# A change to a kernel

A Trainium2 kernel in raw Bass. Each change is traced through the code before it is run; then its result is given, and at the end why.

## The inputs

From the reference program:

~~~python
D_MODEL = 1024
BATCH = 1
SEQ = 512
DEPTH = 1
DEC_BATCH = 1
DEC_SEQ = 64
PAST_LEN = 512
CHUNK = 64
SSM_WIDTH = D_MODEL
SSM_GROUP = 16
SSM_GROUPS = SSM_WIDTH // SSM_GROUP
SSM_STATE = 64
N_HEADS = 16
HEAD_DIM = 64
N_KV_HEADS = 4
Q_PER_KV = N_HEADS // N_KV_HEADS
ATT_WIDTH = N_HEADS * HEAD_DIM
KV_WIDTH = N_KV_HEADS * HEAD_DIM
WINDOW = 128
WIN_CHUNKS = WINDOW // CHUNK
N_MEM = 256
X_HEADS = 4
X_HEAD_DIM = D_MODEL // X_HEADS
X_WIDTH = X_HEADS * X_HEAD_DIM
D_FF = 4 * D_MODEL
EPS = 1e-6
NEG_INF = -1e30
OFF_Q = SSM_WIDTH
OFF_K = OFF_Q + ATT_WIDTH
OFF_V = OFF_K + KV_WIDTH
OFF_GS = OFF_V + KV_WIDTH
OFF_GA = OFF_GS + D_MODEL
IN_WIDTH = OFF_GA + D_MODEL
kernel_name = "hybrid_s5_swa_streaming_step"
~~~

The reference program's inputs, by name, type and shape:

~~~text
x_prompt: float32 [1, 512, 1024]
x_sample: float32 [1, 64, 1024]
mem_prompt: float32 [1, 256, 1024]
cache_win_k: float32 [1, 1, 128, 4, 64]
cache_win_v: float32 [1, 1, 128, 4, 64]
state_ssm_re: float32 [1, 1, 64, 64]
state_ssm_im: float32 [1, 1, 64, 64]
cache_mem_k: float32 [1, 1, 256, 4, 256]
cache_mem_v: float32 [1, 1, 256, 4, 256]
norm_mix_pre: float32 [1, 1024]
norm_mix_post: float32 [1, 1024]
w_in: float32 [1, 1024, 4608]
ssm_a_re: float32 [1, 64, 64]
ssm_a_im: float32 [1, 64, 64]
ssm_log_dt: float32 [1, 64]
ssm_b_re: float32 [1, 64, 64, 16]
ssm_b_im: float32 [1, 64, 64, 16]
ssm_c_re: float32 [1, 64, 16, 64]
ssm_c_im: float32 [1, 64, 16, 64]
ssm_d: float32 [1, 1024]
w_glu: float32 [1, 1024, 1024]
attn_sinks: float32 [1, 16]
p_ssm: float32 [1, 1024, 1024]
p_att: float32 [1, 1024, 1024]
w_out: float32 [1, 1024, 1024]
norm_x_pre: float32 [1, 1024]
norm_x_post: float32 [1, 1024]
norm_mem: float32 [1, 1024]
w_xq: float32 [1, 1024, 1024]
w_xk: float32 [1, 1024, 1024]
w_xv: float32 [1, 1024, 1024]
w_xo: float32 [1, 1024, 1024]
norm_ff_pre: float32 [1, 1024]
norm_ff_post: float32 [1, 1024]
w_ff1: float32 [1, 1024, 4096]
w_ff2: float32 [1, 4096, 1024]
~~~

## The kernel

This version passes the check below. Parts that the changes do not touch are left out, as marked.

~~~python
import math
from contextlib import ExitStack
import concourse.bass as bass
from concourse import mybir
F32 = mybir.dt.float32
F32R = mybir.dt.float32r
I32 = mybir.dt.int32
ACT = mybir.ActivationFunctionType
ALU = mybir.AluOpType
AX = mybir.AxisListType
P = 128
D = 1024
KT = D // P
TP, TS = 512, 64
TT = TP + TS
HT = TT // 2
EPS = 1e-6
NMEM = 256
# ... lines 19 to 25 left out
PB = 4
# ... lines 27 to 31 left out
T_Z, T_PATT, T_GLU, T_PSSM, T_WOUT = 0, 36, 44, 52, 60
T_XK, T_XV, T_XQ, T_XO, T_FF = 68, 76, 84, 92, 100
QUARTERS = 4
T_END = T_FF + 16 * QUARTERS
AHEAD = 3
SSM_SLABS = {m: list(range(12 + 3 * m, 15 + 3 * m)) for m in range(8)}
G_MIX_PRE, G_MIX_POST, G_X_PRE, G_X_POST, G_MEM, G_FF_PRE, G_FF_POST, G_D = range(8)
# ... lines 39 to 42 left out
        self.eng, self.sem, self.base, self.k, self.i, self.per = eng, sem, 0, 0, None, 0
# ... lines 44 to 54 left out
def build(nc, a):
    ds = bass.ds
    ctx = ExitStack()
    with ctx:
        def at(off, name, shape, dt=F32):
            with ExitStack() as s:
                if off:
                    s.enter_context(nc.sbuf_tensor(f"below_{name}", [P, off // 4], F32))
                return s.enter_context(nc.sbuf_tensor(name, shape, dt))
        X0 = 5120
        A0 = X0 + KT * TT * 4
        W0 = A0 + 2 * KT * TT * 4
        N0 = W0 + 10 * KT * P * 4
        Z0 = N0 + 5 * TT * 4
        S0 = Z0 + 20 * TT * 4
        ident = at(0, "ident", [P, P])
        ones = at(512, "ones", [P, P])
        gains = at(1024, "gains", [P, 64])
        eps = at(1280, "eps", [P, 1])
# ... lines 74 to 85 left out
        memss = at(3840, "memss", [P, 8])
        mxw = at(3872, "mxw", [P, 8])
        xss = at(3904, "xss", [P, 3, 8])
# ... lines 89 to 95 stand in the diff
        wraw = [at(W0 + s * 4096, f"wraw{s}", [P, KT, P]) for s in range(2)]
        wH = [at(W0 + (2 + s) * 4096, f"wH{s}", [P, KT, P], F32R) for s in range(4)]
        wL = [at(W0 + (6 + s) * 4096, f"wL{s}", [P, KT, P], F32R) for s in range(4)]
        sq = at(N0, "sq", [P, 2, TT])
        raw = at(N0 + 2 * TT * 4, "raw", [P, 2, TT])
        acc = at(N0 + 4 * TT * 4, "acc", [P, TT])
        z = at(Z0, "z", [P, 20, TT])
        Q0 = Z0 + 8 * TT * 4
        q4 = at(Q0, "q4", [P, 4, TT // CH, 2 * CH])
        K0 = Z0 + 16 * TT * 4
# ... lines 106 to 112 left out
        def nxt(name, shape, dt=F32):
# ... lines 114 to 152 left out
        bias = nxt("bias", [P, 8, 192])
# ... lines 154 to 167 left out
        bH = at(S0, "bH", [P, KT, TT], F32R)
        bL = at(S0 + KT * TT * 4, "bL", [P, KT, TT], F32R)
# ... lines 170 to 174 left out
        memr = at(S0 + 46080, "memr", [P, D])
        rs = at(S0 + 50176, "rs", [P, TT])
        memn = at(N0 + 2 * TT * 4, "memn", [P, D])
        mk = at(S0, "mk", [P, 2, D])
        mv = at(S0 + 8192, "mv", [P, 2, D])
# ... lines 180 to 197 stand in the diff
        sp_ = ctx.enter_context(nc.psum_tensor("sp", [P, 4, 512], F32))
        x_copy = nc.dram_tensor("x_scratch", (P, KT * TT), F32).ap()
        gates = nc.dram_tensor("gates_scratch", (16, P, TT), F32).ap()
# ... lines 201 to 207 left out
        def sem(name):
            return ctx.enter_context(nc.semaphore(name))
# ... lines 210 to 218 left out
        w_loaded = [sem(f"w_loaded{s}") for s in range(2)]
# ... lines 220 to 225 left out
        smv_loaded = sem("smv_loaded")
        stored = sem("stored")
        state_stored = sem("state_stored")
        mem_stored = sem("mem_stored")
        wh_done = sem("wh_done")
        wl_done = sem("wl_done")
        gemm_done = sem("gemm_done")
        evac_act = sem("evac_act")
        evac_dve = sem("evac_dve")
        in_h = sem("in_h")
        in_l = sem("in_l")
# ... lines 237 to 256 left out
        rs_ready = sem("rs_ready")
# ... lines 258 to 314 left out
        xpt_cp = sem("xpt_cp")
        xo_ps = sem("xo_ps")
        ca_h = sem("ca_h")
# ... lines 318 to 323 stand in the diff
        yh_ready = sem("yh_ready")
        xtok_ps = sem("xtok_ps")
        xtok_cp = sem("xtok_cp")
        unit_ps = sem("unit_ps")
        ff2_evac = sem("ff2_evac")
# ... lines 329 to 336 left out
        w_of = {n: a[n][0].rearrange("(k p) c -> p k c", p=P)
                for n in ("w_in", "p_att", "w_glu", "p_ssm", "w_out", "w_xk", "w_xv", "w_xq", "w_xo", "w_ff1")}
        w_ff2 = a["w_ff2"][0].rearrange("(k p) c -> p k c", p=P)
        tok = [(i * P, min(P, TT - i * P)) for i in range(5)]
# ... lines 341 to 358 stand in the diff
        XD = {1: 0, 3: 8, 5: 16}
        SUM_BANK = {1: 0, 2: 0, 3: 2, 4: 2, 5: 2}
# ... lines 361 to 363 left out
        def _(sp):
            def load_w(t, s, src):
                if not isinstance(t, int) or t >= 2:
                    sp.wait_ge(wl_done, t - 1)
                sp.dma_start(wraw[s][:], src).then_inc(w_loaded[s], 16)
            for i, (t0, n) in enumerate(tok):
                src = a["x_prompt"][0, t0:t0 + n, :] if i < 4 else a["x_sample"][0]
                sp.dma_start(xin[0:n, i, :], src).then_inc(x_loaded[i], 16)
# ... lines 372 to 376 left out
            for i, name in enumerate(("ssm_a_re", "ssm_a_im", None, "state_ssm_re", "state_ssm_im")):
                if name:
                    src = a[name][0] if len(a[name].shape) == 3 else a[name][0, 0]
# ... lines 380 to 393 left out
            with sp.Fori(5, 18) as i:
                for j in range(2):
                    load_w(2 * i + j, j, w_of["w_in"][:, :, ds(256 * i + j * P, P)])
# ... lines 397 to 403 stand in the diff
                            for s in range(2):
                                sp.wait_ge(gate_stored[s], 16 * 8)
# ... lines 406 to 415 left out
                    if (t0 == T_PSSM and j >= 6) or (t0 == T_WOUT and j < 2):
                        n = (6 + j if t0 == T_PSSM else 14 + j)
                        sp.wait_ge(gsig_ready, n - 1)
                        sp.dma_start(gate[:, n % 2], gates[n - 8]).then_inc(gate_loaded[n % 2], 16)
                    if t0 == T_WOUT and j in (0, 3):
                        i = j // 3
# ... lines 422 to 433 stand in the diff
                    load_w(T_FF + 16 * q + j, j % 2, w_of["w_ff1"][:, :, 1024 * q + j * P:1024 * q + (j + 1) * P])
                for j in range(8):
                    c, i = j // 4, j % 4
                    t = T_FF + 8 + 16 * q + j
                    sp.wait_ge(wl_done, t - 1)
                    sp.dma_start(wraw[j % 2][:].rearrange("p (k a) c -> p k (a c)", k=2),
                                 w_ff2[:, 8 * q + 2 * i:8 * q + 2 * i + 2, 512 * c:512 * c + 512]).then_inc(w_loaded[j % 2], 16)
            for u in range(4):
                if u == 3:
                    sp.wait_ge(yh_ready, 1)
                    sp.dma_start(a["y_sample"][0], oh[0:TS].rearrange("p c x -> p (c x)")).then_inc(stored, 16)
                sp.wait_ge(y_ready, u + 1)
                sp.dma_start(a["y_prompt"][0][u * P:(u + 1) * P, :], oT[:, u, :]).then_inc(stored, 16)
# ... lines 447 to 450 left out
        def _(pool):
# ... lines 452 to 547 left out
            def add_square(n, k):
                pool.wait_ge(sq_ready, SQUARES[n] + k + 1)
                g.tensor_tensor(acc[:], acc[:], sq[:, k % 2], ALU.add).then_inc(sq_used, 1)
                pool.wait_ge(sq_used, ADDS[n] + k)
            def add_x(first, k):
                pool.wait_ge(x_part, first + k + 1)
                g.tensor_tensor(x[:, k, :], x[:, k, :], raw[:, k % 2, :], ALU.add).then_inc(x_done, 1)
            for k in range(1, KT):
                add_square(1, k)
            pool.wait_ge(x_back, 16)
            for k in range(KT):
                add_x(0, k)
# ... lines 560 to 569 stand in the diff
                else:
                    pool.wait_ge(ff2_evac, 37 + u)
                g.tensor_tensor(o_tile(u, c), o_tile(u, 0) if c == 0 else s_tile(u), gff[:, 512 * c:512 * c + 512], ALU.mult) \
                 .then_inc(gained, 1)
            pool.wait_ge(gff_loaded, 16)
            for c in range(2):
                for u in range(4):
                    gain(u, c)
# ... lines 578 to 584 stand in the diff
            s_ = nc.scalar
            def split_h(t, j):
                w, s = j % 2, j % 4
                act.wait_ge(w_loaded[w], 8 * (t - w) + 16)
                if not isinstance(t, int) or t >= 4:
                    act.wait_ge(gemm_done, t - 3)
                s_.activation(wH[s][:], wraw[w][:], ACT.Copy).then_inc(wh_done, 1)
            def result(j):
                return gp[:, 2 * (j % 2):2 * (j % 2) + 2, 0:HT]
            def halves(ap):
                return ap.rearrange("p (h c) -> p h c", h=2)
            act.dma_start(gmix[:], a["norm_mix_pre"][0].partition_broadcast(P)).then_inc(gmix_loaded, 16)
# ... lines 597 to 606 left out
            def row_h(i):
                t0, n = tok[i]
# ... lines 609 to 624 left out
            def square(n, src, k):
                if k == 0:
                    if n > 1:
                        act.wait_ge(sum_ps, n - 1)
                    s_.activation(acc[:], src, ACT.Square).then_inc(sq_ready, 1)
                else:
                    if k > 2:
                        act.wait_ge(sq_used, ADDS[n] + k - 2)
                    s_.activation(sq[:, k % 2], src, ACT.Square).then_inc(sq_ready, 1)
            def square_for_pe(src, k):
                if k >= 2:
                    act.wait_ge(x4_used, k - 1)
                s_.activation(sq[:, k % 2], src, ACT.Square).then_inc(sq_ready, 1)
            def root(n):
                act.wait_ge(sum_ps, n)
                s_.activation(rms[0:TG, 0, 0:NTG], sp_[0:TG, SUM_BANK[n], HT:HT + NTG], ACT.Sqrt, bias=eps[0:TG, 0:1], scale=1.0 / D) \
                  .then_inc(root_ready, 1)
            def keep_rstd(n, i):
                act.wait_ge(rstd_ps, n)
                s_.activation(halves(rs[:]), sp_[:, 0:2, 0:HT], ACT.Copy).then_inc(rs_ready, 1)
            def cut_x(gain, k):
                s_.activation(aH[:, k, :], x[:, k, :], ACT.Copy, scale=gains[:, 8 * gain + k:8 * gain + k + 1]).then_inc(in_h, 1)
# ... lines 647 to 875 left out
            def evac_mem(t, j):
# ... lines 877 to 879 left out
                dst = mkT[:, j, :] if t < T_XV else mvT[:, j % 2, :]
                s_.activation(dst, gp[:, 2 * (j % 2), 0:NMEM], ACT.Copy).then_inc(evac_act, 1)
            for j in range(16):
# ... lines 883 to 885 left out
                if 2 <= j < 2 + KT:
                    act.wait_ge(x_done, j - 1)
# ... lines 888 to 891 left out
                if j == 14:
                    keep_rstd(2, 1)
            for i in range(4):
                act.wait_ge(smk_ps, i + 1)
                s_.activation(smkT[:, 2 * i:2 * i + 2, :],
                              sp_[:, 2 + i % 2, :].rearrange("p (k c) -> p k c", k=2), ACT.Copy).then_inc(smk_cp, 1)
# ... lines 898 to 905 stand in the diff
                if i >= 2:
                    act.wait_ge(xpt_ps, 2 * i - 2)
                for h in range(4):
                    last = s_.activation(pc[i % 2][0:n, h, :], gp[0:n, 2 * (i % 2) + h // 2, (h % 2) * NMEM:(h % 2 + 1) * NMEM],
                                         ACT.Exp, bias=negm[0:n, i % 2, h:h + 1], scale=1.0 / 16,
                                         accum_out=den[0:n, i % 2, h:h + 1])
                last.then_inc(xp_ready, 1)
            def cross_out(i):
                t0, n = tok[i]
# ... lines 915 to 917 left out
                s_.activation(ptc[:, 0:2, :, 0:n].rearrange("p h m q -> p (h m) q"),
                              sp_[:, 0, :].rearrange("p (i q) -> p i q", i=4)[:, :, 0:n], ACT.Copy).then_inc(xpt_cp, 1)
                act.wait_ge(xpt_ps, 2 * i + 2)
                s_.activation(ptc[:, 2:4, :, 0:n].rearrange("p h m q -> p (h m) q"),
                              sp_[:, 1, :].rearrange("p (i q) -> p i q", i=4)[:, :, 0:n], ACT.Copy).then_inc(xpt_cp, 1)
# ... lines 923 to 948 stand in the diff
                                     accum_out=tst[:, c, u:u + 1])
# ... lines 950 to 975 stand in the diff
                        split_h(t + AHEAD, j + AHEAD)
            for u in range(4):
# ... lines 978 to 987 left out
        def _(dve):
            seq = Chain(dve, dve_seq)
            v = nc.vector
            def split_l(t, j):
                w, s = j % 2, j % 4
                dve.wait_ge(wh_done, t + 1)
                v.tensor_tensor(wL[s][:], wraw[w][:], wH[s][:], ALU.subtract).then_inc(wl_done, 1)
            def result(j):
                return gp[:, 2 * (j % 2):2 * (j % 2) + 2, 0:HT]
            def halves(ap):
                return ap.rearrange("p (h c) -> p h c", h=2)
# ... lines 999 to 1042 left out
            def inverse(n):
                dve.wait_ge(root_ready, n)
                v.reciprocal(rms[0:TG, 1, 0:NTG], rms[0:TG, 0, 0:NTG]).then_inc(rinv_ready, 1)
# ... lines 1046 to 1048 left out
            def cut_x(gain, k):
                n_in[0] += 1
                dve.wait_ge(in_h, n_in[0])
                v.scalar_tensor_tensor(aL[:, k, :], x[:, k, :], gains[:, 8 * gain + k:8 * gain + k + 1], aH[:, k, :],
                                       ALU.mult, ALU.subtract).then_inc(in_l, 1)
# ... lines 1054 to 1059 left out
            def post_norm_with_pool(n, gain, pre, between=None):
                inverse(n)
                dve.wait_ge(rstd_ps, n)
                for k in range(KT):
                    if k >= 2:
                        dve.wait_ge(x_done, XD[n] + k - 1)
                    scaled(n, gain, k).then_inc(x_part, 1)
                    if between:
                        between(k)
                    if k:
                        cut_x(pre, k - 1)
                cut_x(pre, KT - 1)
# ... lines 1072 to 1337 left out
            for i in range(5):
                if i < 4:
                    cross_norm(i + 1)
                if i < 3:
                    cross_max(i + 2)
# ... lines 1343 to 1359 stand in the diff
                u = UNITS[n]
                if n < 4:
                    dve.wait_ge(unit_ps, 8 * q + 4 * c + n + 1)
                else:
                    dve.wait_ge(gemm_done, T_FF + 16 * q + 8 + 4 * c + 4)
                dst = s_tile(u) if q == 3 and c == 1 else o_tile(u, c)
                if q == 0:
                    v.tensor_copy(dst, FF2_BANK[c][u]).then_inc(ff2_evac, 1)
                else:
                    v.tensor_tensor(dst, o_tile(u, c), FF2_BANK[c][u], ALU.add).then_inc(ff2_evac, 1)
            def finish_unit(u, roots):
                dve.wait_ge(root5_ready, roots)
                if u == "h":
                    seq(v.reciprocal(tst[0:TS, 4, 4:5], tst[0:TS, 3, 4:5]))
                    v.scalar_tensor_tensor(oh[0:TS], sp_[0:TS, 2:4, :], tst[0:TS, 4, 4:5],
                                           gff[0:TS].rearrange("p (c x) -> p c x", c=2), ALU.mult, ALU.mult).then_inc(th_ready, 1)
                else:
                    seq(v.reciprocal(tst[:, 4, u:u + 1], tst[:, 3, u:u + 1]))
# ... lines 1378 to 1395 stand in the diff
                for j in range(8):
                    t = T_FF + 8 + 16 * q + j
                    if q < QUARTERS - 1 or j + AHEAD < 8:
                        split_l(t + AHEAD, j + AHEAD)
# ... lines 1400 to 1404 left out
            v.tensor_scalar(tst[0:TS, 2, 4:5], tst[0:TS, 0, 4:5], 1.0 / D, EPS, ALU.mult, ALU.add).then_inc(bias5_ready, 1)
# ... lines 1406 to 1416 left out
        def _(pe):
            mm = nc.tensor.matmul
            tr = nc.tensor.transpose
            def gemm(t, j, xh, xl, free, ready=None, cols=((0, HT), (HT, HT)), middle=None):
                pe.wait_ge(wl_done, t + 1)
                if free is not None:
                    pe.wait_ge(*free)
                s, b = j % 4, 2 * (j % 2)
                for k in range(KT):
                    if middle and k == KT // 2:
                        middle()
                    if ready is not None:
                        pe.wait_ge(in_l, ready + k + 1)
                    for w, y in ((wH[s], xh), (wH[s], xl), (wL[s], xh)):
                        for h, (c0, n) in enumerate(cols):
                            last = mm(gp[:, b + h, 0:n], w[:, k, :], y[:, k, c0:c0 + n],
                                      start=(k == 0 and w is wH[s] and y is xh),
                                      stop=(k == KT - 1 and w is wL[s]))
                last.then_inc(gemm_done, 1)
# ... lines 1436 to 1464 left out
            def sums(n):
                pe.wait_ge(sq_used, ADDS[n] + KT - 1)
                for i in range(NTG):
                    last = mm(sp_[0:TG, SUM_BANK[n], HT + i:HT + i + 1], acc[:, i * TG:(i + 1) * TG], ones[:, 0:1], start=True, stop=True)
                last.then_inc(sum_ps, 1)
            def sum_on_pe(n, k):
                pe.wait_ge(sq_ready, SQUARES[n] + k + 1)
                for i in range(NTG):
                    last = mm(sp_[0:TG, SUM_BANK[n], HT + i:HT + i + 1], sq[:, k % 2, i * TG:(i + 1) * TG], ones[:, 0:1],
                              start=(k == 0 and i == 0), stop=(k == KT - 1 and i == NTG - 1), skip_group_check=True)
                last.then_inc(x4_used, 1) if k < KT - 1 else last.then_inc(sum_ps, 1)
            def spread(n):
                pe.wait_ge(rinv_ready, n)
                for i in range(NTG):
                    last = mm(sp_[:, i // 3, (i % 3) * TG:(i % 3 + 1) * TG], rms[0:TG, 1, i:i + 1].broadcast_to([TG, P]),
                              ident[0:TG, 0:TG], start=True, stop=True)
                last.then_inc(rstd_ps, 1)
# ... lines 1482 to 1712 left out
            for j in range(8):
                free = (evac_dve, 16 + j - 1) if j < 2 else (evac_act, ACT_BEFORE[T_WOUT] + j - 1)
# ... lines 1715 to 1717 left out
            def kv_turn(i):
# ... lines 1719 to 1721 left out
                src = mkT[:, i, :] if i < 8 else mvT[:, i % 2, :]
# ... lines 1723 to 1735 left out
            for i in range(4):
# ... lines 1737 to 1740 left out
                for k in range(2):
                    for m in range(2):
# ... lines 1743 to 1751 stand in the diff
                if i < 2:
                    pe.wait_ge(evac_dve, DVE_BEFORE[T_XO])
                else:
                    pe.wait_ge(xp_ready, i - 1)
                for h in range(4):
                    for d in range(2):
                        last = mm(gp[0:n, 2 * (i % 2) + h // 2, (h % 2) * NMEM:(h % 2 + 1) * NMEM],
                                  xq[:, 2 * h + d, t0:t0 + n], keys[:, 2 * h + d, :], start=(d == 0), stop=(d == 1))
                last.then_inc(xs_ps, 1)
# ... lines 1761 to 1766 stand in the diff
                        pe.wait_ge(xpt_cp, 2 * i - 1 + half)
                    for h in range(2):
                        for m in range(2):
                            last = tr(sp_[:, half, (2 * h + m) * P:(2 * h + m) * P + n],
# ... lines 1771 to 1775 left out
                if i:
                    pe.wait_ge(ca_l, i)
                for k in range(KT):
                    for m in range(2):
                        last = mm(sp_[:, 2 + k // 4, (k % 4) * P:(k % 4) * P + n], vals[:, m, k * P:(k + 1) * P],
# ... lines 1781 to 1845 stand in the diff
                pe.wait_ge(fold_ready, 1)
                pe.wait_ge(ff2_evac, 35 if c == 0 else 36)
                mm(sp_[0:TS, 2 + c, :], fold[:, 0:TS], oh[:, 0, :] if c == 0 else s1h[:], start=True, stop=True).then_inc(fold_ps, 1)
            def ff2(q, c):
                if c == 0:
# ... lines 1851 to 1857 stand in the diff
                for i in range(4):
                    t = T_FF + 16 * q + 8 + 4 * c + i
                    s = (4 * c + i) % 4
                    pe.wait_ge(wl_done, t + 1)
                    order = [(kk, n) for kk in range(2) for n in range(5)] if i < 3 else [(kk, n) for n in range(5) for kk in range(2)]
                    for kk, n in order:
                        k, u = 2 * i + kk, UNITS[n]
                        if q == 3 and (c, i, n, kk) in ((1, 1, 0, 0), (1, 3, 4, 0)):
# ... lines 1866 to 1879 stand in the diff
                    last.then_inc(gemm_done, 1)
            for q in range(QUARTERS):
# ... lines 1882 to 1904 left out
    for name, shape in _OUTS:
# ... lines 1906 to 1909 left out
~~~

## The check

Each version is built for the chip and then run in the instruction-level simulator with its race detector on. The run must end, and the outputs must be finite and agree with the reference within bounds. A version can fail by a data race, a semaphore race, a deadlock, NaN or inf, wrong values, a read of memory that it has not written, or a refusal by the build. The simulator fills memory that was never written with NaN and refuses most reads of bytes that still belong to an earlier tile.

## Change 1, to the kernel above

~~~diff
--- before.py
+++ after.py
@@ -89,7 +89,8 @@
         rms = at(4032, "rms", [P, 2, 8])
         magic = at(4096, "magic", [P, 2])
         tst = at(4128, "tst", [P, 6, 5])
-        fold = at(4352, "fold", [P, P])
+        nst = at(4256, "nst", [P, 8, 5])
+        fold = at(4608, "fold", [P, P])
         x = at(X0, "x", [P, KT, TT])
         aH = at(A0, "aH", [P, KT, TT], F32R)
         aL = at(A0 + KT * TT * 4, "aL", [P, KT, TT], F32R)
@@ -180,18 +181,24 @@
         mkT = at(S0 + 16384, "mkT", [P, KT, NMEM])
         smk = at(S0 + 24576, "smk", [P, 2, D])
         mvT = at(S0 + 32768, "mvT", [P, 2, NMEM])
-        smkT = at(Q0, "smkT", [P, KT, NMEM])
-        smv = at(Q0 + 8192, "smv", [P, 2, D])
+        smkT = at(K0, "smkT", [P, KT, NMEM])
+        smv = at(N0, "smv", [P, 2, D])
         xq = at(Z0, "xq", [P, KT, TT])
         pc = [at(S0 + 32768 + b * 4096, f"pc{b}", [P, 4, NMEM]) for b in range(2)]
         ptc = at(S0 + 40960, "ptc", [P, 4, 2, P])
         oT = at(Z0, "oT", [P, 4, D])
-        oh = at(Z0 + 4 * D * 4, "oh", [P, 2, 512])
-        xT = at(Z0 + 5 * D * 4, "xT", [P, 5, D])
-        gff = at(S0 + 36864, "gff", [P, D])
-        fH = at(S0, "fH", [P, KT, TT + TS], F32R)
-        fL = at(S0 + KT * (TT + TS) * 4, "fL", [P, KT, TP], F32R)
-        dump = at(A0, "dump", [P, 10, 512])
+        xT = at(Q0, "xT", [P, 4, D])
+        oh = at(S0 + 40960, "oh", [P, 2, 512])
+        xh = at(S0 + 46080, "xh", [P, D])
+        fH = at(A0, "fH", [P, KT, TT + TS], F32R)
+        fL = at(A0 + KT * (TT + TS) * 4, "fL", [P, KT, TP], F32R)
+        g3 = at(X0, "g3", [P, D])
+        g4 = at(X0 + 4096, "g4", [P, D])
+        gff = at(X0 + 8192, "gff", [P, D])
+        ndump = at(X0 + 12288, "ndump", [P, D])
+        h0s = at(N0, "h0s", [P, 512])
+        h1s = at(N0 + 2048, "h1s", [P, 512])
+        dump = at(S0, "dump", [P, 10, 512])
         s1 = at(N0, "s1", [P, 4, 512])
         s1h = at(N0 + 8192, "s1h", [P, 512])
         gp = ctx.enter_context(nc.psum_tensor("gp", [P, 4, 512], F32))
@@ -318,6 +325,21 @@
         ca_l = sem("ca_l")
         x_done = sem("x_done")
         gff_loaded = sem("gff_loaded")
+        g3_loaded = sem("g3_loaded")
+        g4_loaded = sem("g4_loaded")
+        xo_unit = sem("xo_unit")
+        og_ready = sem("og_ready")
+        hc_ready = sem("hc_ready")
+        ss0_ready = sem("ss0_ready")
+        ss1_ready = sem("ss1_ready")
+        r3_ready = sem("r3_ready")
+        x2_ready = sem("x2_ready")
+        ss4_ready = sem("ss4_ready")
+        r4_ready = sem("r4_ready")
+        xnr_ready = sem("xnr_ready")
+        rows_ps = sem("rows_ps")
+        bh_done = sem("bh_done")
+        bl_done = sem("bl_done")
         fold_ready = sem("fold_ready")
         fold_ps = sem("fold_ps")
         th_ready = sem("th_ready")
@@ -341,18 +363,35 @@
         UNITS = ("h", 0, 1, 2, 3)
         FF2_BANK = ({"h": gp[:, 0, :], 0: sp_[:, 0, :], 1: sp_[:, 1, :], 2: sp_[:, 2, :], 3: sp_[:, 3, :]},
                     {"h": gp[:, 0, :], 0: gp[:, 1, :], 1: gp[:, 2, :], 2: gp[:, 3, :], 3: sp_[:, 0, :]})
-        FF1_PAIR = [["g0", "g1", "s", "g0", "g1", "s", "g0", "g1"]] + [["s", "g0", "g1", "s", "g0", "g1", "s", "g1"]] * 3
+        ROWS = (0, 1, "h", 2, 3)
+        XO_BANK = ({"h": gp[:, 0, :], 0: gp[:, 1, :], 1: gp[:, 2, :], 2: gp[:, 3, :], 3: sp_[:, 0, :]},
+                   {0: sp_[:, 1, :], 1: sp_[:, 2, :], "h": gp[:, 0, :], 2: sp_[:, 3, :], 3: gp[:, 1, :]})
+        ROW_BANKS = {0: sp_[:, 0:2], 1: sp_[:, 2:4], "h": sp_[:, 0:2], 2: sp_[:, 2:4], 3: sp_[:, 0:2]}
+        FF1_PAIR = [[None, None, None, None, "g0", "g1", "s", "g1"]] + [["s", "g0", "g1", "s", "g0", "g1", "s", "g1"]] * 3
         PAIR = {"g0": gp[:, 0:2], "g1": gp[:, 2:4], "s": sp_[:, 2:4]}
-        X_TILES = {(0, 4): 0, (1, 2): 1, (1, 5): 2, (2, 2): 3, (2, 5): "h"}
+        def xo_done(c, u):
+            if u == "h" and c < 2:
+                return (fold_ps, c + 1)
+            order = UNITS if c == 0 else ROWS
+            n = order.index(u)
+            return (xo_unit, 4 * c + n + 1) if n < 4 else (gemm_done, T_XO + 4 * c + 4)
+        def x_row(u):
+            return xh[0:TS] if u == "h" else xT[:, u, :]
+        def o_row(u):
+            return oh[0:TS].rearrange("p c x -> p (c x)") if u == "h" else oT[:, u, :]
+        def stat(i, u):
+            return nst[0:TS, i, 4:5] if u == "h" else nst[:, i, u:u + 1]
+        def row_tokens(u):
+            return (TP, TS) if u == "h" else (u * P, P)
         def o_tile(u, c):
             return oh[:, c, :] if u == "h" else oT[:, u, 512 * c:512 * c + 512]
         def s_tile(u):
             return s1h[:] if u == "h" else s1[:, u, :]
         row_ps = [sp_[:, 0:2], sp_[:, 2:4], gp[:, 2:4], sp_[:, 0:2], sp_[:, 2:4]]
-        IN_X0, IN_ATT, IN_Y, IN_Y2, IN_MIX, IN_X1, IN_X2, IN_FF = (8 * n for n in range(8))
+        IN_X0, IN_ATT, IN_Y, IN_Y2, IN_MIX, IN_X1, IN_FF = (8 * n for n in range(7))
         N_RAW = 16
         ACT_BEFORE = {T_Z: 0, T_PATT: 36, T_GLU: 36, T_PSSM: 44, T_WOUT: 44, T_XK: 52, T_XQ: 68}
-        DVE_BEFORE = {T_Z: 0, T_PATT: 0, T_GLU: 8, T_PSSM: 8, T_WOUT: 16, T_XK: 16, T_XQ: 16, T_XO: 24, T_FF: 32}
+        DVE_BEFORE = {T_Z: 0, T_PATT: 0, T_GLU: 8, T_PSSM: 8, T_WOUT: 16, T_XK: 16, T_XQ: 16, T_XO: 24, T_FF: 24}
         TG = 96
         NTG = TT // TG
         ADDS = {1: 0, 2: 7, 3: 14, 5: 21}
@@ -397,7 +436,13 @@
             for t0, name in ((T_PATT, "p_att"), (T_GLU, "w_glu"), (T_PSSM, "p_ssm"), (T_WOUT, "w_out"), (T_XK, "w_xk"),
                              (T_XV, "w_xv"), (T_XQ, "w_xq"), (T_XO, "w_xo")):
                 for j in range(8):
-                    load_w(t0 + j, j % 2, w_of[name][:, :, j * P:(j + 1) * P])
+                    if t0 == T_XO:
+                        c, i = j // 4, j % 4
+                        sp.wait_ge(wl_done, t0 + j - 1)
+                        sp.dma_start(wraw[j % 2][:].rearrange("p (k a) c -> p k (a c)", k=2),
+                                     w_of[name][:, 2 * i:2 * i + 2, 512 * c:512 * c + 512]).then_inc(w_loaded[j % 2], 16)
+                    else:
+                        load_w(t0 + j, j % 2, w_of[name][:, :, j * P:(j + 1) * P])
                     if t0 == T_PATT and j >= 3:
                         load_gate = j - 3
                         if load_gate == 0:
@@ -422,12 +467,16 @@
                         if i == 1:
                             sp.wait_ge(memr_used, 1)
                         sp.dma_start(memr[:], a["mem_prompt"][0, i * P:(i + 1) * P, :]).then_inc(mem_loaded[i], 16)
-                    if t0 == T_XO and j == 5:
-                        sp.wait_ge(gemm_done, T_XO + 1)
-                        sp.dma_start(gff[:], a["norm_ff_post"][0].partition_broadcast(P)).then_inc(gff_loaded, 16)
+                    if t0 == T_XO and j == 4:
+                        sp.wait_ge(xtok_cp, 5)
+                        for dst, vec, done in ((g3, "norm_x_post", g3_loaded), (g4, "norm_ff_pre", g4_loaded),
+                                                (gff, "norm_ff_post", gff_loaded)):
+                            sp.dma_start(dst[:], a[vec][0].partition_broadcast(P)).then_inc(done, 16)
                     if t0 == T_XK and j == 4:
                         sp.wait_ge(gemm_done, T_XK)
                         sp.dma_start(smk[:], a["cache_mem_k"][0, 0].rearrange("(m p) h d -> p m (h d)", p=P)).then_inc(smk_loaded, 16)
+                    if t0 == T_XQ and j == 5:
+                        sp.wait_ge(rs_ready, 1)
                         sp.dma_start(smv[:], a["cache_mem_v"][0, 0].rearrange("(m p) h d -> p m (h d)", p=P)).then_inc(smv_loaded, 16)
             for q in range(QUARTERS):
                 for j in range(8):
@@ -560,10 +609,6 @@
                 if k >= 2:
                     add_square(2, k - 1)
             add_square(2, KT - 1)
-            for k in range(1, KT):
-                add_square(3, k)
-            for k in range(KT):
-                add_x(8, k)
             def gain(u, c):
                 if c == 0:
                     pool.wait_ge(ssq_ready, u + 1)
@@ -578,7 +623,7 @@
                     if c and u == 2:
                         pool.wait_ge(th_ready, 1)
                         y = oh[0:TS].rearrange("p c x -> p (c x)")
-                        g.tensor_tensor(y, y, xT[0:TS, 4, :], ALU.add).then_inc(yh_ready, 1)
+                        g.tensor_tensor(y, y, x_row("h"), ALU.add).then_inc(yh_ready, 1)
         @block.scalar
         def _(act):
             seq = Chain(act, act_seq)
@@ -898,8 +943,14 @@
             act.wait_ge(kvt_cp, 16)
             act.dma_start(a["mem_k_prompt"][0, 0].rearrange("(m p) h d -> p m (h d)", p=P), mk[:]).then_inc(mem_stored, 16)
             act.dma_start(a["mem_v_prompt"][0, 0].rearrange("(m p) h d -> p m (h d)", p=P), mv[:]).then_inc(mem_stored, 16)
+            def x_copy_tok(u, n):
+                act.wait_ge(xtok_ps, n + 1)
+                rows = row_tokens(u)[1]
+                s_.activation(x_row(u).rearrange("p (b c) -> p b c", b=2), sp_[0:rows, 0:2, :], ACT.Copy).then_inc(xtok_cp, 1)
             for j in range(8):
                 split_h(T_XQ + j + AHEAD, j + AHEAD)
+                if 2 <= j < 7:
+                    x_copy_tok(ROWS[j - 2], j - 2)
             def cross_soft(i):
                 n = tok[i][1]
                 act.wait_ge(xm_ready, i + 1)
@@ -923,26 +974,62 @@
                 if i < 3:
                     cross_soft(i + 2)
                 act.wait_ge(xo_ps, i + 1)
-                s_.activation(aH[:, :, t0:t0 + n].rearrange("p (b k) q -> p b k q", b=2),
+                s_.activation(fH[:, :, t0:t0 + n].rearrange("p (b k) q -> p b k q", b=2),
                               sp_[:, 2:4, :].rearrange("p b (k q) -> p b k q", k=4)[:, :, :, 0:n], ACT.Copy).then_inc(ca_h, 1)
             cross_soft(0)
             cross_soft(1)
             for i in range(5):
                 cross_out(i)
-            for j in range(8):
+            def square_out(c, u, n):
+                act.wait_ge(*xo_done(c, u))
+                src = XO_BANK[c][u] if u != "h" else gp[0:TS, 2 + c, :]
+                done, i = ((ss0_ready, 0), (ss1_ready, 1))[c]
+                s_.activation(ndump[0:src.shape[0], 0:512], src, ACT.Square, accum_out=stat(i, u)).then_inc(done, 1)
+                act.wait_ge(done, n)
+            def out_root(u, n):
+                square_out(1, u, n)
+                s_.activation(stat(3, u), stat(1, u), ACT.Sqrt, bias=stat(2, u), scale=1.0 / D).then_inc(r3_ready, 1)
+            def x2_root(u, n):
+                act.wait_ge(x2_ready, n)
+                rows = row_tokens(u)[1]
+                s_.activation(ndump[0:rows], x_row(u), ACT.Square, accum_out=stat(5, u)).then_inc(ss4_ready, 1)
+                act.wait_ge(ss4_ready, n)
+                s_.activation(stat(6, u), stat(5, u), ACT.Sqrt, bias=eps[0:rows, 0:1], scale=1.0 / D).then_inc(r4_ready, 1)
+            def rows_h(u, n):
+                act.wait_ge(rows_ps, n)
+                t0, rows = row_tokens(u)
+                s_.activation(bH[:, :, t0:t0 + rows].rearrange("p (b k) q -> p b k q", b=2),
+                              ROW_BANKS[u].rearrange("p b (k q) -> p b k q", k=4)[:, :, :, 0:rows], ACT.Copy).then_inc(bh_done, 1)
+            for j in range(5):
                 split_h(T_XO + j + AHEAD, j + AHEAD)
-                act.wait_ge(evac_dve, DVE_BEFORE[T_XO] + j + 1)
-                square(3, o[:, j, :], j)
-            root(3)
-            for k in range(KT):
-                act.wait_ge(x_done, 8 + k + 1)
-                cut_x(G_FF_PRE, k)
-                square_for_pe(x[:, k, :], k)
-            root(4)
-            keep_rstd(4, 2)
+            for u in range(4):
+                square_out(0, u, u + 1)
+            seq(s_.activation(nst[:, 2, 0:4], nst[:, 0, 0:4], ACT.Identity, bias=eps[:, 0:1], scale=1.0 / D))
+            split_h(T_FF, 0)
+            square_out(0, "h", 5)
+            seq(s_.activation(stat(2, "h"), stat(0, "h"), ACT.Identity, bias=eps[0:TS, 0:1], scale=1.0 / D))
+            split_h(T_FF + 1, 1)
+            act.wait_ge(mem_stored, 16 * 2)
+            out_root(0, 1)
+            x2_root(0, 1)
+            out_root(1, 2)
+            out_root("h", 3)
+            rows_h(0, 1)
+            x2_root(1, 2)
+            out_root(2, 4)
+            x2_root("h", 3)
+            rows_h(1, 2)
+            x2_root(2, 4)
+            split_h(T_FF + 2, 2)
+            out_root(3, 5)
+            rows_h("h", 3)
+            x2_root(3, 5)
+            rows_h(2, 4)
+            split_h(T_FF + 3, 3)
+            rows_h(3, 5)
             def square_unit(u, c):
                 if u == "h":
-                    act.wait_ge(fold_ps, c + 1)
+                    act.wait_ge(fold_ps, c + 3)
                     return s_.activation(dump[0:TS, 5 * c + 4, :], sp_[0:TS, 2 + c, :], ACT.Square, accum_out=tst[0:TS, c, 4:5])
                 act.wait_ge(ff2_evac, 32 + 5 * c + u)
                 return s_.activation(dump[:, 5 * c + u, :], o_tile(u, 0) if c == 0 else s_tile(u), ACT.Square,
@@ -950,26 +1037,16 @@
             def root_unit(i, n):
                 s_.activation(tst[0:n, 3, i:i + 1], tst[0:n, 1, i:i + 1], ACT.Sqrt, bias=tst[0:n, 2, i:i + 1], scale=1.0 / D) \
                   .then_inc(root5_ready, 1)
-            def x_copy_tok(u, n):
-                act.wait_ge(xtok_ps, n + 1)
-                if u == "h":
-                    s_.activation(xT[0:TS, 4, :].rearrange("p (b c) -> p b c", b=2), sp_[0:TS, 0:2, :], ACT.Copy).then_inc(xtok_cp, 1)
-                else:
-                    s_.activation(xT[:, u, :].rearrange("p (b c) -> p b c", b=2), sp_[:, 0:2, :], ACT.Copy).then_inc(xtok_cp, 1)
-            act.wait_ge(mem_stored, 16 * 2)
-            n_x = 0
             for q in range(QUARTERS):
                 for j in range(8):
                     t = T_FF + 16 * q + j
-                    split_h(t + AHEAD, j + AHEAD)
+                    if q or j:
+                        split_h(t + AHEAD, j + AHEAD)
                     act.wait_ge(evac_dve, DVE_BEFORE[T_FF] + 8 * q + j + 1)
                     act.wait_ge(in_l, IN_FF + 8 * q + j - 1)
                     s_.activation(sq[:, j % 2], raw[:, j % 2], ACT.Square).then_inc(raw_ready, 1)
                     act.wait_ge(raw_ready, N_RAW + 8 * q + j + 1)
                     s_.activation(fH[:, j, 0:TT], sq[:, j % 2], ACT.Copy).then_inc(in_h, 1)
-                    if (q, j) in X_TILES:
-                        x_copy_tok(X_TILES[q, j], n_x)
-                        n_x += 1
                 for j in range(8):
                     t = T_FF + 8 + 16 * q + j
                     if q < QUARTERS - 1 or j + AHEAD < 8:
@@ -1343,17 +1420,74 @@
                 t0, n = tok[i]
                 dve.wait_ge(ca_h, i + 1)
                 c = slice(t0, t0 + n)
-                v.tensor_tensor(aL[:, :, c].rearrange("p (b k) q -> p b k q", b=2),
+                dst = fL[:, :, c] if i < 4 else fH[:, :, TT:TT + TS]
+                v.tensor_tensor(dst.rearrange("p (b k) q -> p b k q", b=2),
                                 sp_[:, 2:4, :].rearrange("p b (k q) -> p b k q", k=4)[:, :, :, 0:n],
-                                aH[:, :, c].rearrange("p (b k) q -> p b k q", b=2), ALU.subtract).then_inc(ca_l, 1)
-            for j in range(8):
+                                fH[:, :, c].rearrange("p (b k) q -> p b k q", b=2), ALU.subtract).then_inc(ca_l, 1)
+            def out_gain(c, u):
+                if c == 0:
+                    dve.wait_ge(ss0_ready, 5 if u == "h" else u + 1)
+                else:
+                    dve.wait_ge(ss1_ready, ROWS.index(u) + 1)
+                src = XO_BANK[c][u] if u != "h" else gp[0:TS, 2 + c, :]
+                v.tensor_tensor(o_row(u)[:, 512 * c:512 * c + 512], src, g3[0:src.shape[0], 512 * c:512 * c + 512], ALU.mult) \
+                 .then_inc(og_ready, 1)
+            def half_copy(c):
+                dve.wait_ge(xo_unit, 1 if c == 0 else 7)
+                v.tensor_copy((h0s, h1s)[c][:], gp[:, 0, :]).then_inc(hc_ready, 1)
+            def row_x2(u, n):
+                dve.wait_ge(r3_ready, n)
+                seq(v.reciprocal(stat(4, u), stat(3, u)))
+                dve.wait_ge(og_ready, {0: 6, 1: 7, 2: 8, "h": 9, 3: 10}[u])
+                v.scalar_tensor_tensor(x_row(u), o_row(u), stat(4, u), x_row(u), ALU.mult, ALU.add).then_inc(x2_ready, 1)
+            def row_xn(u, n):
+                dve.wait_ge(r4_ready, n)
+                seq(v.reciprocal(stat(7, u), stat(6, u)))
+                rows = row_tokens(u)[1]
+                v.scalar_tensor_tensor(o_row(u), x_row(u), stat(7, u), g4[0:rows], ALU.mult, ALU.mult).then_inc(xnr_ready, 1)
+            def rows_l(u, n):
+                dve.wait_ge(bh_done, n)
+                t0, rows = row_tokens(u)
+                v.tensor_tensor(bL[:, :, t0:t0 + rows].rearrange("p (b k) q -> p b k q", b=2),
+                                ROW_BANKS[u].rearrange("p b (k q) -> p b k q", k=4)[:, :, :, 0:rows],
+                                bH[:, :, t0:t0 + rows].rearrange("p (b k) q -> p b k q", b=2), ALU.subtract).then_inc(bl_done, 1)
+            for j in range(5):
                 split_l(T_XO + j + AHEAD, j + AHEAD)
-                dve.wait_ge(gemm_done, T_XO + j + 1)
-                v.tensor_copy(halves(o[:, j, :]), result(j)).then_inc(evac_dve, 1)
-            dve.wait_ge(evac_dve, DVE_BEFORE[T_FF])
-            post_norm_with_pool(3, G_X_POST, G_FF_PRE)
-            inverse(4)
-            dve.wait_ge(rs_ready, 2)
+            for h in range(2):
+                last = v.tensor_tensor(fold[:, 64 * h:64 * h + 64], ident[:, 64 * h:64 * h + 64], ident[:, 64 - 64 * h:128 - 64 * h], ALU.add)
+            last.then_inc(fold_ready, 1)
+            dve.wait_ge(xtok_cp, 5)
+            half_copy(0)
+            dve.wait_ge(g3_loaded, 16)
+            for u in range(4):
+                out_gain(0, u)
+            split_l(T_FF, 0)
+            out_gain(0, "h")
+            split_l(T_FF + 1, 1)
+            out_gain(1, 0)
+            row_x2(0, 1)
+            out_gain(1, 1)
+            half_copy(1)
+            dve.wait_ge(g4_loaded, 16)
+            row_xn(0, 1)
+            row_x2(1, 2)
+            out_gain(1, 2)
+            rows_l(0, 1)
+            row_xn(1, 2)
+            out_gain(1, "h")
+            row_x2("h", 3)
+            rows_l(1, 2)
+            row_x2(2, 4)
+            row_xn("h", 3)
+            out_gain(1, 3)
+            row_x2(3, 5)
+            split_l(T_FF + 2, 2)
+            row_xn(2, 4)
+            rows_l("h", 3)
+            row_xn(3, 5)
+            split_l(T_FF + 3, 3)
+            rows_l(2, 4)
+            rows_l(3, 5)
             def pair(q, j):
                 return PAIR[FF1_PAIR[q][j]][:, :, 0:HT]
             def evac_unit(q, c, n):
@@ -1378,18 +1512,19 @@
                     dve.wait_ge(gained, 5 + u)
                     v.scalar_tensor_tensor(oT[:, u, :], oT[:, u, :], tst[:, 4, u:u + 1], xT[:, u, :], ALU.mult, ALU.add) \
                      .then_inc(y_ready, 1)
-            for h in range(2):
-                last = v.tensor_tensor(fold[:, 64 * h:64 * h + 64], ident[:, 64 * h:64 * h + 64], ident[:, 64 - 64 * h:128 - 64 * h], ALU.add)
-            last.then_inc(fold_ready, 1)
             for q in range(QUARTERS):
                 for j in range(8):
                     t = T_FF + 16 * q + j
                     dve.wait_ge(gemm_done, t + 1)
                     if j >= 2:
                         dve.wait_ge(raw_ready, N_RAW + 8 * q + j - 1)
-                    v.scalar_tensor_tensor(halves(raw[:, j % 2]), pair(q, j), 0.0, halves(rs[:]), ALU.max, ALU.mult) \
-                     .then_inc(evac_dve, 1)
-                    split_l(t + AHEAD, j + AHEAD)
+                    if q == 0 and j < 4:
+                        v.tensor_scalar(raw[:, j % 2, 0:256], gp[:, j, 0:256], 0.0, None, ALU.max)
+                        v.tensor_scalar(raw[:, j % 2, 256:TT], sp_[:, j, 0:320], 0.0, None, ALU.max).then_inc(evac_dve, 1)
+                    else:
+                        v.tensor_scalar(halves(raw[:, j % 2]), pair(q, j), 0.0, None, ALU.max).then_inc(evac_dve, 1)
+                    if q or j:
+                        split_l(t + AHEAD, j + AHEAD)
                     dve.wait_ge(in_h, n_in[0] + 8 * q + j + 1)
                     v.tensor_tensor(fH[:, j, TT:TT + TS], sq[:, j % 2, TP:TT], fH[:, j, TP:TT], ALU.subtract)
                     v.tensor_tensor(fL[:, j, :], sq[:, j % 2, 0:TP], fH[:, j, 0:TP], ALU.subtract).then_inc(in_l, 1)
@@ -1743,9 +1878,19 @@
                         c = (2 * i + k) * P
                         last = tr(sp_[:, 2 + i % 2, (2 * k + m) * P:(2 * k + m + 1) * P], smk[:, m, c:c + P], ident[:])
                 last.then_inc(smk_ps, 1)
+            def turn_x(u, n):
+                pe.wait_ge(rs_ready, 1)
+                if n:
+                    pe.wait_ge(xtok_cp, n)
+                t0, rows = row_tokens(u)
+                for k in range(KT):
+                    last = tr(sp_[0:rows, k // 4, (k % 4) * P:(k % 4 + 1) * P], x[:, k, t0:t0 + rows], ident[:])
+                last.then_inc(xtok_ps, 1)
             for j in range(8):
                 free = (evac_act, ACT_BEFORE[T_XQ] + j - 1) if j < 2 else (evac_dve, DVE_BEFORE[T_XQ] + j - 1)
                 gemm(T_XQ + j, j, aH, aL, free, IN_X1 if j == 0 else None)
+                if 1 <= j < 6:
+                    turn_x(ROWS[j - 1], j - 1)
             def cross_scores(i):
                 t0, n = tok[i]
                 keys = mkT if i < 4 else smkT
@@ -1761,6 +1906,8 @@
             def cross_mix(i):
                 n = tok[i][1]
                 vals = mv if i < 4 else smv
+                if i == 4:
+                    pe.wait_ge(smv_loaded, 16)
                 pe.wait_ge(xn_ready, i + 1)
                 for half in range(2):
                     if i:
@@ -1781,65 +1928,127 @@
                                   ptc[:, k // 2, m, 0:n], start=(m == 0), stop=(m == 1))
                 last.then_inc(xo_ps, 1)
             pe.wait_ge(smk_cp, 4)
-            pe.wait_ge(smv_loaded, 16)
             cross_scores(0)
             cross_scores(1)
             for i in range(5):
                 cross_mix(i)
             pe.wait_ge(ca_l, 5)
             pe.wait_ge(xp_ready, 5)
-            for j in range(8):
-                free = None if j < 2 else (evac_dve, DVE_BEFORE[T_XO] + j - 1)
-                gemm(T_XO + j, j, aH, aL, free)
-            sums(3)
-            spread(3)
+            def by_token(dst, s, k, kk, u):
+                if u == "h":
+                    passes = [(fH[:, k, TP:TT + TS], w) for w in (wH[s], wL[s])]
+                else:
+                    c0 = slice(u * P, (u + 1) * P)
+                    passes = [(fH[:, k, c0], wH[s]), (fH[:, k, c0], wL[s]), (fL[:, k, c0], wH[s])]
+                for m, (y, w) in enumerate(passes):
+                    wk = w[:].rearrange("p k c -> p (k c)")[:, 512 * kk:512 * kk + 512]
+                    last = mm(dst, y, wk, start=(k == 0 and m == 0), stop=(k == KT - 1 and m == len(passes) - 1))
+                return last
+            def fold_half(c):
+                pe.wait_ge(fold_ready, 1)
+                pe.wait_ge(hc_ready, c + 1)
+                pe.wait_ge(og_ready, 2 + c)
+                pe.wait_ge(ss0_ready, 2 + c)
+                mm(gp[0:TS, 2 + c, :], fold[:, 0:TS], (h0s, h1s)[c][:], start=True, stop=True).then_inc(fold_ps, 1)
+            def turn_row(u, n):
+                pe.wait_ge(xnr_ready, n)
+                if u == 1:
+                    pe.wait_ge(ss1_ready, 4)
+                if n >= 3:
+                    pe.wait_ge(bl_done, n - 2)
+                rows = row_tokens(u)[1]
+                for k in range(KT):
+                    last = tr(ROW_BANKS[u][:, k // 4, (k % 4) * P:(k % 4) * P + rows], o_row(u)[:, k * P:(k + 1) * P], ident[0:rows, 0:rows])
+                last.then_inc(rows_ps, 1)
+            for i in range(4):
+                pe.wait_ge(wl_done, T_XO + i + 1)
+                for kk, n in [(kk, n) for kk in range(2) for n in range(5)] if i < 3 else [(kk, n) for n in range(5) for kk in range(2)]:
+                    last = by_token(XO_BANK[0][UNITS[n]], i, 2 * i + kk, kk, UNITS[n])
+                    if i == 3 and kk == 1 and n < 4:
+                        last.then_inc(xo_unit, 1)
+                last.then_inc(gemm_done, 1)
+            for i in range(2):
+                pe.wait_ge(wl_done, T_XO + 4 + i + 1)
+                if i == 1:
+                    fold_half(0)
+                for kk in range(2):
+                    for u in (0, 1, 2, "h", 3):
+                        if i == 0 and kk == 0 and u == "h":
+                            pe.wait_ge(hc_ready, 1)
+                        if i == 0 and kk == 0 and u == 3:
+                            pe.wait_ge(og_ready, 1)
+                            pe.wait_ge(ss0_ready, 1)
+                        last = by_token(XO_BANK[1][u], i, 2 * i + kk, kk, u)
+                last.then_inc(gemm_done, 1)
+            pe.wait_ge(wl_done, T_XO + 8)
+            for n, u in enumerate(ROWS):
+                for i in range(2, 4):
+                    if u == 2 and i == 3:
+                        fold_half(1)
+                        turn_row(0, 1)
+                    for kk in range(2):
+                        last = by_token(XO_BANK[1][u], i, 2 * i + kk, kk, u)
+                last.then_inc(xo_unit, 1) if n < 4 else last.then_inc(gemm_done, 2)
+            turn_row(1, 2)
+            def first_ff1(j, h):
+                c0, n = ((0, 256), (256, 320))[h]
+                d = (gp, sp_)[h][:, j, 0:n]
+                for k in range(KT):
+                    for w, y in ((wH[j], bH), (wH[j], bL), (wL[j], bH)):
+                        last = mm(d, w[:, k, :], y[:, k, c0:c0 + n], start=(k == 0 and w is wH[j] and y is bH),
+                                  stop=(k == KT - 1 and w is wL[j]))
+                if h:
+                    last.then_inc(gemm_done, 1)
+            pe.wait_ge(bl_done, 2)
+            for j in range(4):
+                pe.wait_ge(wl_done, T_FF + j + 1)
+                if j == 1:
+                    pe.wait_ge(og_ready, 10)
+                    pe.wait_ge(ss1_ready, 5)
+                if j == 2:
+                    pe.wait_ge(og_ready, 5)
+                    pe.wait_ge(ss0_ready, 5)
+                first_ff1(j, 0)
+                if j < 3:
+                    turn_row(ROWS[j + 2], j + 3)
+            pe.wait_ge(bl_done, 5)
+            for j in range(4):
+                first_ff1(j, 1)
             EV = DVE_BEFORE[T_FF]
             def parts(q, j, ks):
                 t = T_FF + 16 * q + j
                 s, d = j % 4, PAIR[FF1_PAIR[q][j]]
                 for k in ks:
-                    for w, y in ((wH[s], aH), (wH[s], aL), (wL[s], aH)):
+                    for w, y in ((wH[s], bH), (wH[s], bL), (wL[s], bH)):
                         for h in range(2):
                             last = mm(d[:, h, 0:HT], w[:, k, :], y[:, k, h * HT:(h + 1) * HT],
-                                      start=(k == 0 and w is wH[s] and y is aH),
+                                      start=(k == 0 and w is wH[s] and y is bH),
                                       stop=(k == KT - 1 and w is wL[s]))
                 if ks[-1] == KT - 1:
                     last.then_inc(gemm_done, 1)
             def begin(q, j):
                 pe.wait_ge(wl_done, T_FF + 16 * q + j + 1)
                 p = FF1_PAIR[q][j]
+                if q == 0:
+                    pe.wait_ge(evac_dve, EV + {4: 2, 5: 4, 6: 4, 7: 6}[j])
+                    return
                 before = [i for i in range(j) if FF1_PAIR[q][i] == p]
                 if before:
                     pe.wait_ge(evac_dve, EV + 8 * q + before[-1] + 1)
-                elif q == 0:
-                    pe.wait_ge(evac_dve, EV)
                 else:
                     pe.wait_ge(ff2_evac, 10 * (q - 1) + {"s": 5, "g0": 7, "g1": 9}[p])
-            def turn_x(u, n):
-                pe.wait_ge(rs_ready, 2)
-                if n:
-                    pe.wait_ge(xtok_cp, n)
-                t0, n = (TP, TS) if u == "h" else (u * P, P)
-                for k in range(KT):
-                    last = tr(sp_[0:n, k // 4, (k % 4) * P:(k % 4 + 1) * P], x[:, k, t0:t0 + n], ident[:])
-                last.then_inc(xtok_ps, 1)
             def ff1(q):
+                if q == 0:
+                    for j in range(4, 8):
+                        begin(q, j)
+                        parts(q, j, range(KT))
+                    return
                 for j in range(2):
                     begin(q, j)
                 for k in range(KT):
-                    if q == 0:
-                        pe.wait_ge(in_l, IN_X2 + k + 1)
                     for j in range(2):
                         parts(q, j, [k])
-                    if q == 0:
-                        sum_on_pe(4, k)
-                if q == 0:
-                    spread(4)
                 for j in range(2, 8):
-                    if (q, j) in X_TILES:
-                        if q:
-                            pe.wait_ge(ff2_evac, 10 * q)
-                        turn_x(X_TILES[q, j], list(X_TILES).index((q, j)))
                     begin(q, j)
                     parts(q, j, range(KT))
             def fold_rows(c):
@@ -1851,7 +2060,6 @@
                     pe.wait_ge(evac_dve, EV + 8 * q + 7)
                     if q:
                         pe.wait_ge(ff2_evac, 10 * q)
-                    pe.wait_ge(xtok_cp, (1, 3, 5, 5)[q])
                 else:
                     pe.wait_ge(evac_dve, EV + 8 * q + 8)
                     pe.wait_ge(ff2_evac, 10 * q + 2)
@@ -1866,14 +2074,7 @@
                             fold_rows(0 if i == 1 else 1)
                         if c == 0 and (n == 0 or i == 3):
                             pe.wait_ge(in_l, IN_FF + 8 * q + k + 1)
-                        if u == "h":
-                            passes = [(fH[:, k, TP:TT + TS], w) for w in (wH[s], wL[s])]
-                        else:
-                            c0 = slice(u * P, (u + 1) * P)
-                            passes = [(fH[:, k, c0], wH[s]), (fH[:, k, c0], wL[s]), (fL[:, k, c0], wH[s])]
-                        for m, (y, w) in enumerate(passes):
-                            wk = w[:].rearrange("p k c -> p (k c)")[:, 512 * kk:512 * kk + 512]
-                            last = mm(FF2_BANK[c][u], y, wk, start=(k == 0 and m == 0), stop=(k == KT - 1 and m == len(passes) - 1))
+                        last = by_token(FF2_BANK[c][u], s, k, kk, u)
                         if k == KT - 1:
                             if n < 4:
                                 last.then_inc(unit_ps, 1)
~~~

### Trace

1. Hunks in order:
- Addresses: `nst` at 4256, `fold` to 4608. `smkT` to K0, `smv` to N0, `xT` to Q0, `oh`/`xh` into S0. `fH`/`fL` to A0, `g3`/`g4`/`gff`/`ndump` over x, `h0s`/`h1s` at N0, `dump` to S0.
- Semaphores: 15 more.
- Tables: `ROWS`, `XO_BANK`, `ROW_BANKS`, `FF1_PAIR`. `IN_FF` becomes 48, `DVE_BEFORE[T_FF]` 24.
- SP: w_xo tiles in 512-column form, gains loaded at XO j==4, `smv` at XQ j==5.
- Pool: norm 3 sums and adds go.
- ACT, DVE, PE: x is turned to rows during XQ. XO runs by token, with row norms and a turn back into bH/bL. The first four FF1 tiles are split at token 256.

2. Addresses. X0=5120, A0=23552, W0=60416, N0=101376, Z0=112896, S0=158976. `tst` ends at 4248; `nst` is 4256..4416; `fold` 4608..5120 ends at X0. `fH` takes 8·640·4=20480 and `fL` 16384, together 36864, exactly W0−A0. `ndump` ends at X0+16384, inside x's 18432. `xh` ends at S0+50176, where `rs` starts. `smkT` ends at Z0+45056, below 46080. No live pair overlaps here; time overlap follows.

3. Is x overwritten too early? SP does `sp.wait_ge(xtok_cp, 5)` before loading g3, g4 and gff. Each copy follows a `turn_x`, and PE had passed every `in_l` wait of XQ. The first `ndump` write waits for `xo_unit`, later still. Closed.

4. `smv` at N0 covers sq and part of raw. Its DMA waits `rs_ready` 1, from `keep_rstd(2, 1)`, which follows the norm 2 sums and thus the pool adds. PE waits `smv_loaded` at i==4. `h0s` is written after `xo_unit` 1, later on PE than `cross_mix(4)`. Closed.

5. `turn_x` writes sp 0:2. The first waits `rs_ready` 1, the rest `xtok_cp` n. ACT at j=5 needs gemm_done T_XQ+5 before its fourth copy; PE has already issued gemms 0..4, so no cycle. `cross_mix(0)` reuses sp 0 after `xn_ready`, which depends on `cross_soft(0)`, after ACT's fifth copy. Closed.

6. `fH` over aH/aL: ACT writes only after `xo_ps`, behind all XQ gemms. For i=4 the low part goes to columns 576..640, so `fH[:, k, TP:TT + TS]` holds 64 high and 64 low tokens, which the fold adds. PE waits `ca_l` 5.

7. XO counts. Weight slots: T_XO=92, tile 4c+i in slot i, matching `by_token(..., i, 2 * i + kk, ...)` and the loader. gemm_done gains 4+2+2=8, reaching 100. `xo_unit` gains 4 then 4; c=1 gives 5 (0), 6 (1), 7 (h), 8 (2), and `half_copy(1)` waits 7. Splits T_FF..T_FF+3 wait 97, 98, 99, 100, each covering the last reader of its slot.

8. XO banks. Pass c=1 writes sp1, sp2, sp3, free since `ca_l` and the ptc copies. gp0 is guarded by `hc_ready` 1; gp1 (c=0 unit 0) by og 1 and ss0 1. `fold_half(0)` into gp2 waits og 2 and ss0 2, its old unit being 1. `fold_half(1)` into gp3 waits 3 and 3. The Trainium skill's PSUM page makes even two reads of one bank by different engines a collision: does `square_out` meet `out_gain`? DVE waits `ss0_ready` u+1, or 5 for h, or `ss1_ready` index+1, each incremented by the ACT read itself. Closed.

9. Could the long interleave lock? ACT splits T_FF at gemm 97; PE's first c=1 tile needs hc 1, og 1, ss0 1, all available. `fold_half(0)` gives `fold_ps` 1, ACT gives ss0 5, DVE og 5. PE finishes rows 0, 1, h (xo_unit 5, 6, 7), then `fold_half(1)` needs hc 2. DVE reaches it after `out_gain(1, 1)`, which needs ss1 2; ACT gives that after x2_ready 1, which DVE has given. `turn_row(0, 1)` needs xnr 1: DVE runs `row_xn(0, 1)` next, with r4 1 present.
PE then ends row 2 (xo_unit 8). ACT does `rows_h(0)`, `x2_root(1)`, `out_root(2, 4)`; DVE passes ss1 4, bh 1, r4 2. Row h's x2_ready 3 follows, then `turn_row(1, 2)`.

10. Tail of that chain: PE `first_ff1(0, 0)` needs bl 2 and wl 101. `turn_row("h", 3)` needs xnr 3, which DVE issues before `out_gain(1, 3)`. ACT splits T_FF+2 at gemm 99, gives ss1 5, then copies h. PE j=1 waits og 10 and ss1 5, turns row 2 on xnr 4 and bl 2; PE j=2 needs wl 103, turns row 3 on xnr 5 and bl 3. `split_l(T_FF + 3, 3)` comes after `row_xn(3, 5)`, and ACT reaches its split after rows_ps 4. SP's load of 103 needs wl_done 102, already met. No cycle.

11. og order is 0,1,2,3,h (1..5), then (1,0)=6, (1,1)=7, (1,2)=8, (1,h)=9, (1,3)=10, equal to the dict in `row_x2`. r3, r4, x2, xnr, bh and bl all follow ROWS.

12. Row banks. Row 0 into sp0:1: xnr 1 implies unit 3 of c=0 and unit 0 of c=1 were read. Row 1 into sp2:3: `ss1_ready` 4 and xnr 2, after `out_gain(1, 2)`. Rows h, 2, 3 wait bl 1, 2, 3, the prior users. `first_ff1(j, 0)`: gp0 is free through hc 2, gp1 by og 10/ss1 5, gp2 by og 5/ss0 5, gp3 by og 9, implied. Half 1 waits bl 5. Each `first_ff1` group has a bank of its own, so one start flag there never clears the bits of another of these groups.

13. S0 reuse: ACT waits `mem_stored` 32 before bH, over mk/mv. bL covers mkT, smk and pc0, read by PE before `rows_ps`. `oh` covers ptc, read before `fold_ps`. `dump` covers bH/bL only after ff2_evac 32, when all FF1 is finished.

14. Same-engine hazards: `ndump` is rewritten only after `act.wait_ge(done, n)` or ss4. Statistics use `seq` or those waits before being read on ACT and DVE. `stat(2)` is ss0/D+eps, the bias of the root of ss1/D: correct RMS. g3 then the residual, g4 then normalised rows, match both norms; FF1 therefore drops `rs`.

15. FF1 q=0: j<4 evacuates 256+320=576 columns, and the second op's increment follows the first write on DVE. ACT's read leans on that in-order completion, as with the fH/fL pair. `begin` 4,5,6,7 wait 2,4,4,6 evacuations: gp0:1 by two, gp2:3 by four, sp2:3 by four, pair g1 by six. FF2 c=0 waits EV+7, freeing sp and gp0. In `in_l`, norm 3's eight are gone, so 48 agrees. fold_ps for FF2 is now c+3 in `square_unit`; other users of it, if any, stand in omitted lines.

16. Operands: the half copies and gains use one PSUM input each with SBUF outputs; turned rows are 64 or 128 partitions from 0. Pool touches only SBUF in `x_row("h")`. The semaphore total cannot be formed.

17. The riskiest access is `fold_half(1)` and row turns into banks still read by ACT and DVE; `pe.wait_ge(og_ready, 2 + c)`, `ss0_ready` and the `bl_done` waits close it. No fault follows from the printed lines, so the forecast is a pass, with residual risk in the omitted lines.

Verdict before the run: it passes the check (chance of passing: 84 in 100).

### Result

The version passed the check.

## Why change 1 passed

A near version failed with a data race:

~~~text
PsumBankConflict: PSUM bank conflict (core 0): DVE READ(gp) and the earlier Activation READ(gp) both use PSUM bank 1, partitions 0-31, and nothing orders them: the earlier instruction is Activation instruction #641 and engine DVE is only synchronized with Activation instructions through #640.
Prior Instruction I-2068 : ACT Activation wait:S[xo_unit]>=2 out=[dt.float32@ndump_set:[[1024, 128], [1, 512]], dt.float32@nst_set:[[40, 128], [1, 1]]] in=[dt.float32@gp_set+512:[[2048, 128], [1, 512]], 0, 1, 0] func=ActivationFunctionType.Square  update:S[ss0_ready]++1
[cut]
~~~

From that version to this one:

~~~diff
--- before.py
+++ after.py
@@ -1426,5 +1426,8 @@
                                 fH[:, :, c].rearrange("p (b k) q -> p b k q", b=2), ALU.subtract).then_inc(ca_l, 1)
             def out_gain(c, u):
-                dve.wait_ge(*xo_done(c, u))
+                if c == 0:
+                    dve.wait_ge(ss0_ready, 5 if u == "h" else u + 1)
+                else:
+                    dve.wait_ge(ss1_ready, ROWS.index(u) + 1)
                 src = XO_BANK[c][u] if u != "h" else gp[0:TS, 2 + c, :]
                 v.tensor_tensor(o_row(u)[:, 512 * c:512 * c + 512], src, g3[0:src.shape[0], 512 * c:512 * c + 512], ALU.mult) \
~~~

The place most likely to break is the pair of reads of each token-layout output bank: ACT squares it in `square_out` while DVE scales it in `out_gain`. Both read one PSUM bank. The deciding rule comes from the Trainium skill's PSUM page and the message: two engines may not touch one bank and quadrant at once, reads included.

The near version made `out_gain` wait on `xo_done(c, u)`, the same PE completion that ACT waits on, so neither reader was ordered against the other. Its message shows ACT's Square, waiting `xo_unit>=2`, on `gp_set+512`. That is gp bank 1, `XO_BANK[0][0]`. The DVE instruction is not named; it is likely `out_gain(0, 0)`.

This version waits `ss0_ready` at `5 if u == "h" else u + 1`, and `ss1_ready` at `ROWS.index(u) + 1`. Those counts are raised by the ACT reads themselves, in the order 0, 1, 2, 3, h and then 0, 1, h, 2, 3, so DVE's gain read starts after ACT's read ends.

PE reuse of the banks is held by waits on both readers, such as `pe.wait_ge(og_ready, 2 + c)` with `pe.wait_ge(ss0_ready, 2 + c)`. `half_copy` needs no such order: it reads gp bank 0, while ACT reads the folded h half from gp bank 2 or 3.

The trace in hindsight. The forecast was right. Step 8 decided it: it asked whether `square_out` meets `out_gain` in one bank and closed that with the `ss0_ready` and `ss1_ready` waits, the very lines the near version lacked. The recounts hold: 15 semaphores, `og_ready` 1 to 10, gemm_done reaching 100, `begin` waits of 2, 4, 4, 6.

Step 4 on the pool adds and step 5 on `xn_ready` rest partly on left-out lines, and step 15 leaves other users of `fold_ps` open. The pass settles these for the simulator, along with the semaphore total that step 16 could not form. Behaviour on the chip is not run.

To carry over. When a change makes ACT and DVE both read a matmul result straight from PSUM, check that one reader is ordered after the other, for example by a wait on the other reader's own increment, since a shared wait on the PE completion leaves the two reads unordered in one bank.
